# A change to a kernel

A Trainium2 kernel in Tile. Each change is traced through the code before it is run; then its result is given, and at the end why.

## The inputs

From the reference program:

~~~python
D_MODEL = 2048
BATCH = 1
SEQ = 256
DEPTH = 1
HEAD_DIM = 128
MOBA_HEADS = 8
MOBA_BLOCK = 256
MOBA_TOPK = 3
MOBA_Q_CHUNK = 32
SB_HEADS = 8
SB_Q_BLOCK = 128
POOL_WINDOWS = (2, 4, 8, 16)
POOL_GROUPS = len(POOL_WINDOWS)
POOL_GROUP = 256
POOL_WIDTH = POOL_GROUP * POOL_GROUPS
MOBA_WIDTH = MOBA_HEADS * HEAD_DIM
SB_WIDTH = SB_HEADS * HEAD_DIM
N_BRANCH = 3
IN_WIDTH = 3 * MOBA_WIDTH + POOL_WIDTH + 3 * SB_WIDTH + N_BRANCH * D_MODEL
D_FF = -(-8 * D_MODEL // (3 * 256)) * 256
REL_BUCKETS = 32
REL_MAX_EXACT = 16
REL_MAX_DIST = 2048
EPS = 1e-6
NEG = -1e30
kernel_name = "hybrid_moba_pool_stickbreak_block"
_drawn_inputs = setup_inputs
def setup_inputs(seed: int = 0) -> dict:
    key = jax.random.key(seed)
    ks = jax.random.split(key, 16)
    nrm = lambda k, shape, fan: jax.random.normal(k, shape, jnp.float32) * (fan ** -0.5)
    return {
        "x": jax.random.normal(ks[0], (BATCH, SEQ, D_MODEL), jnp.float32),
        "norm_mix": 1.0 + 0.02 * jax.random.normal(ks[1], (DEPTH, D_MODEL), jnp.float32),
        "norm_ffn": 1.0 + 0.02 * jax.random.normal(ks[2], (DEPTH, D_MODEL), jnp.float32),
        "w_in": nrm(ks[3], (DEPTH, D_MODEL, IN_WIDTH), D_MODEL),
        "w_pool": nrm(ks[4], (DEPTH, POOL_GROUPS, POOL_GROUP, POOL_GROUP), POOL_GROUP),
        "pool_scale": 1.0 + 0.02 * jax.random.normal(ks[5], (DEPTH, POOL_WIDTH), jnp.float32),
        "w_br_a": nrm(ks[6], (DEPTH, MOBA_WIDTH, D_MODEL), MOBA_WIDTH),
        "w_br_b": nrm(ks[7], (DEPTH, POOL_WIDTH, D_MODEL), POOL_WIDTH),
        "w_br_c": nrm(ks[8], (DEPTH, SB_WIDTH, D_MODEL), SB_WIDTH),
        "w_out": nrm(ks[9], (DEPTH, D_MODEL, D_MODEL), D_MODEL),
        "w_gate": nrm(ks[10], (DEPTH, D_MODEL, D_FF), D_MODEL),
        "w_up": nrm(ks[11], (DEPTH, D_MODEL, D_FF), D_MODEL),
        "w_down": nrm(ks[12], (DEPTH, D_FF, D_MODEL), D_FF),
        "rel_bias": 0.5 * jax.random.normal(ks[13], (MOBA_HEADS, REL_BUCKETS), jnp.float32),
        "norm_final": 1.0 + 0.02 * jax.random.normal(ks[14], (D_MODEL,), jnp.float32),
    }
def setup_inputs(seed=0):
    import zlib
    import numpy as np
    out = dict(_drawn_inputs(seed))
    spreads = {}
    factors = {'norm_mix': 4.138, 'norm_ffn': 12.543, 'pool_scale': 6.064, 'norm_final': 7.749}
    for name, (base, spread) in spreads.items():
        noise = np.random.default_rng([zlib.crc32(name.encode()), seed]).standard_normal(out[name].shape)
        drawn = base * np.exp(spread * noise) if base else spread * noise
        out[name] = __import__('jax').numpy.asarray(drawn.astype(out[name].dtype))
    for name, factor in factors.items():
        out[name] = (out[name] * factor).astype(out[name].dtype)
    return out
~~~

## The kernel

This version passes the check below. Lines that stand in the diff are not repeated here, as marked.

~~~python
from contextlib import ExitStack
import numpy as np
import concourse.bass as bass
import concourse.tile as tile
from concourse import mybir
from concourse._compat import with_exitstack
from concourse.masks import make_identity
F32 = mybir.dt.float32
F32R = mybir.dt.float32r
AF = mybir.ActivationFunctionType
OP = mybir.AluOpType
AX = mybir.AxisListType
P = 128
D_MODEL = 2048
SEQ = 256
HEAD_DIM = 128
HEADS = 8
WIDTH = HEADS * HEAD_DIM
POOL_WINDOWS = (2, 4, 8, 16)
POOL_GROUP = 256
D_FF = 5632
REL_BUCKETS = 32
REL_MAX_EXACT = 16
REL_MAX_DIST = 2048
EPS = 1e-6
NEG = -1e30
NT = SEQ // P
KT = D_MODEL // P
CH = 512
PARTS = ((0, 6), (6, 11))
def bucket_spans():
    n = np.arange(SEQ)
    nf = np.maximum(n, 1).astype(np.float32)
    large = REL_MAX_EXACT + (
        np.log(nf / REL_MAX_EXACT) / np.float32(np.log(REL_MAX_DIST / REL_MAX_EXACT))
        * (REL_BUCKETS - REL_MAX_EXACT)
    ).astype(np.int32)
    b = np.where(n < REL_MAX_EXACT, n, np.minimum(large, REL_BUCKETS - 1))
    return [(int(v), int(n[b == v].min()), int(n[b == v].max())) for v in np.unique(b)]
@with_exitstack
def trunk(ctx: ExitStack, tc: tile.TileContext, x, norm_mix, norm_ffn, w_in, w_pool, pool_scale,
          w_br_a, w_br_b, w_br_c, w_out, w_gate, w_up, w_down, rel_bias, norm_final, out):
    nc = tc.nc
    x, out = x[0], out[0]
    w_in, w_pool, w_out = w_in[0], w_pool[0], w_out[0]
    w_br = (w_br_a[0], w_br_b[0], w_br_c[0])
# ... lines 47 to 56 stand in the diff
        return f"{s}_{uid[0]}"
# ... lines 58 to 68 stand in the diff
            nc.vector.tensor_tensor(lo, src, f32(hi), OP.subtract)
# ... lines 70 to 79 stand in the diff
    nc.scalar.dma_start(nrows[32:40], pool_scale[0].rearrange("(k p) -> k p", p=P))
    rel = const.tile([HEADS, REL_BUCKETS], F32, name="rel")
    nc.scalar.dma_start(rel, rel_bias)
# ... lines 83 to 187 stand in the diff
            nc.gpsimd.tensor_copy(ext[:, SEQ - 1 - hi:SEQ - lo],
                                  rel[:, b:b + 1].to_broadcast([HEADS, hi - lo + 1]))
        ext_d = dram.tile([HEADS, 384], F32, name="ext_d")
        nc.gpsimd.dma_start(ext_d, ext)
        flipped = slot([HEADS, SEQ])
        nc.gpsimd.dma_start(flipped, bass.AP(tensor=ext_d.tensor, offset=ext_d.offset,
                                             ap=[[1, P], [384, HEADS], [1, SEQ]]))
        swap = const.tile([P, P], F32, name="swap")
# ... lines 196 to 292 stand in the diff
            for many, n in ((first, P + 16), (then, P)):
                b = bands[:, at:at + n]
                at += n
                nc.gpsimd.memset(b, 1.0 / w)
                if many is first:
                    for s in range(w - 1):
                        nc.gpsimd.memset(b[:, s:s + 1], 1.0 / (s + 1))
                nc.gpsimd.affine_select(out=b, in_=b, pattern=[[1, n]], base=0, channel_multiplier=-1,
                                        compare_op=OP.is_ge, fill=0.0)
                nc.gpsimd.affine_select(out=b, in_=b, pattern=[[-1, n]], base=w - 1, channel_multiplier=1,
# ... lines 303 to 318 stand in the diff
                nc.tensor.matmul(ps[:, i, :P + 16], u[:, 0, s], first[c2], start=True, stop=False,
                                 skip_group_check=True)
# ... lines 321 to 330 stand in the diff
                                     start=k == 0, stop=k == 1)
# ... lines 332 to 420 stand in the diff
def kernel(**inputs):
    import concourse.bacc as bacc
    from concourse.bass_utils import run_bass_kernel_spmd
    nc = bacc.Bacc("TRN2", target_bir_lowering=False, num_devices=1)
    arrays, args = {}, []
    for n in _INS:
        a = np.ascontiguousarray(inputs[n])
        arrays[f"in_{n}_dram"] = a
        args.append(nc.dram_tensor(f"in_{n}_dram", a.shape, mybir.dt.from_np(a.dtype), kind="ExternalInput").ap())
    for i, (shape, dtype) in enumerate(_OUTS):
        dt = mybir.dt.from_np(np.dtype(dtype))
        args.append(nc.dram_tensor(f"out_{i}_dram", shape, dt, kind="ExternalOutput").ap())
    with tile.TileContext(nc) as tc:
        trunk(tc, *args)
    r = run_bass_kernel_spmd(nc, [arrays], core_ids=[0])
    return r.results[0]["out_0_dram"]
~~~

## The check

Each version is built for the chip and then run in the instruction-level simulator with its race detector on. The run must end, and the outputs must be finite and agree with the reference within bounds. A version can fail by a data race, a semaphore race, a deadlock, NaN or inf, wrong values, a read of memory that it has not written, or a refusal by the build. The simulator fills memory that was never written with NaN and refuses most reads of bytes that still belong to an earlier tile. Tile gives a tile its slot at its first write; tiles of one tag take their slots in the order in which the code first writes them, while other ready work may be reordered; a deadlock over slots is found when the kernel is built.

## Change 1, to the kernel above

~~~diff
--- before.py
+++ after.py
@@ -47,10 +47,11 @@
     w_gate, w_up, w_down = w_gate[0], w_up[0], w_down[0]
     const = ctx.enter_context(tc.tile_pool(name="const", bufs=1))
     slots = ctx.enter_context(tc.tile_pool(name="slots", bufs=14))
-    wpool = ctx.enter_context(tc.tile_pool(name="wpool", bufs=3))
+    wpool = ctx.enter_context(tc.tile_pool(name="wpool", bufs=4))
     work = ctx.enter_context(tc.tile_pool(name="work", bufs=2))
     psum = ctx.enter_context(tc.tile_pool(name="psum", bufs=4, space=bass.MemoryType.PSUM))
     dram = ctx.enter_context(tc.tile_pool(name="dram", bufs=1, space=bass.MemoryType.DRAM))
+    ctx.enter_context(tc.manual_schedule())
     uid = [0]
     def name(s):
         uid[0] += 1
@@ -58,11 +59,19 @@
     def slot(shape, dt=F32):
         return slots.tile([P] + shape, dt, tag="slot", name=name("slot"))
     def wk():
-        return work.tile([P, CH], F32, tag="wk", name=name("wk"), bufs=5)
+        return work.tile([P, CH], F32, tag="wk", name=name("wk"), bufs=8)
+    def t3():
+        return work.tile([P, 768], F32, tag="t3", name=name("t3"), bufs=4)
     def bank(tag, bufs):
         return psum.tile([P, CH], F32, tag=tag, name=name(tag), bufs=bufs)
+    def tp():
+        return bank("tp", 2)
     def f32(ap):
         return ap.bitcast(F32)
+    def cols(n):
+        return slice(n * CH, (n + 1) * CH)
+    def toks(t):
+        return slice(t * P, (t + 1) * P)
     def split(hi, lo, src, scale=None):
         if scale is None:
             nc.scalar.activation(hi, src, AF.Copy)
@@ -70,10 +79,19 @@
         else:
             nc.scalar.activation(hi, src, AF.Copy, scale=scale)
             nc.vector.scalar_tensor_tensor(lo, src, scale, f32(hi), OP.mult, OP.subtract)
+    def branch():
+        return slot([HEADS, SEQ], F32R), slot([HEADS, SEQ], F32R)
+    class Halves:
+        def __init__(self, n=KT):
+            self.hi = [slot([8, SEQ], F32R) for _ in range(n // 8)]
+            self.lo = [slot([8, SEQ], F32R) for _ in range(n // 8)]
+        def __call__(self, kt):
+            return self.hi[kt // 8][:, kt % 8, :], self.lo[kt // 8][:, kt % 8, :]
     xt = [slot([D_MODEL]) for _ in range(NT)]
-    for c in range(4):
+    def load_x(c):
         for t in range(NT):
-            nc.sync.dma_start(xt[t][:, c * CH:(c + 1) * CH], x[t * P:(t + 1) * P, c * CH:(c + 1) * CH])
+            nc.sync.dma_start(xt[t][:, cols(c)], x[toks(t), cols(c)])
+    load_x(0)
     nrows = const.tile([40, P], F32, name="nrows")
     nc.scalar.dma_start(nrows[0:16], norm_mix[0].rearrange("(k p) -> k p", p=P))
     nc.scalar.dma_start(nrows[16:32], norm_ffn[0].rearrange("(k p) -> k p", p=P))
@@ -83,105 +101,173 @@
     ident = const.tile([P, P], F32, name="ident")
     make_identity(nc, ident)
     ncols = const.tile([P, 40], F32, name="ncols")
-    pt = bank("tp", 2)
+    pt = tp()
     nc.tensor.transpose(pt[:, :40], nrows, ident[:40, :40])
     nc.vector.tensor_copy(ncols, pt[:, :40])
-    eps_t = const.tile([P, 1], F32, name="eps_t")
-    nc.vector.memset(eps_t, EPS)
-    def rstd_of(ss, n, tag):
-        a = const.tile([P, 6], F32, name=name(tag))
-        if n > 1:
-            nc.vector.tensor_reduce(a[:, 0:1], ss, AX.X, OP.add)
-            ss = a[:, 0:1]
-        nc.vector.tensor_scalar(a[:, 1:2], ss, 1.0 / D_MODEL, EPS, OP.mult, OP.add)
-        nc.scalar.activation(a[:, 2:3], a[:, 1:2], AF.Sqrt)
-        nc.vector.reciprocal(a[:, 3:4], a[:, 2:3])
-        r = a[:, 3:4]
-        nc.vector.scalar_tensor_tensor(a[:, 4:5], r, r, a[:, 1:2], OP.mult, OP.mult)
-        nc.vector.tensor_scalar(a[:, 4:5], a[:, 4:5], -0.5, 1.5, OP.mult, OP.add)
-        nc.vector.tensor_mul(a[:, 5:6], r, a[:, 4:5])
-        return a[:, 5:6]
-    def transposed(dst_hi, dst_lo, srcs, scale=None):
-        pt = bank("tp", 2)
+    def rstd_of(a):
+        nc.vector.tensor_reduce(a[:, 4:5], a[:, 0:4], AX.X, OP.add)
+        nc.vector.tensor_scalar(a[:, 5:6], a[:, 4:5], 1.0 / D_MODEL, EPS, OP.mult, OP.add)
+        nc.scalar.activation(a[:, 6:7], a[:, 5:6], AF.Sqrt)
+        r = a[:, 7:8]
+        nc.vector.reciprocal(r, a[:, 6:7])
+        nc.vector.scalar_tensor_tensor(a[:, 8:9], r, r, a[:, 5:6], OP.mult, OP.mult)
+        nc.vector.tensor_scalar(a[:, 8:9], a[:, 8:9], -0.5, 1.5, OP.mult, OP.add)
+        nc.vector.tensor_mul(a[:, 9:10], r, a[:, 8:9])
+    def stat(tag):
+        return [const.tile([P, 10], F32, name=name(tag)) for _ in range(NT)]
+    def square_sum(dst, src):
+        nc.scalar.activation(wk(), src, AF.Square, accum_out=dst)
+    def transposed(dst, srcs, scale=None):
+        pt = tp()
         for t in range(NT):
-            nc.tensor.transpose(pt[:, t * P:(t + 1) * P], srcs[t], ident)
-        split(dst_hi, dst_lo, pt[:, :SEQ], scale)
-    class Halves:
-        def __init__(self, n=KT):
-            self.hi = [slot([8, SEQ], F32R) for _ in range(n // 8)]
-            self.lo = [slot([8, SEQ], F32R) for _ in range(n // 8)]
-        def at(self, kt):
-            return self.hi[kt // 8][:, kt % 8, :], self.lo[kt // 8][:, kt % 8, :]
+            nc.tensor.transpose(pt[:, toks(t)], srcs[t], ident)
+        split(*dst, pt[:, :SEQ], scale)
+    st1, st2, st3 = stat("st1"), stat("st2"), stat("st3")
+    rstd1 = [st1[t][:, 9:10] for t in range(NT)]
+    rstd2 = [st2[t][:, 9:10] for t in range(NT)]
+    rstd3 = [st3[t][:, 9:10] for t in range(NT)]
+    qscale = [const.tile([P, 1], F32, name=name("qs")) for _ in range(NT)]
     xT = Halves()
-    for kt in range(KT):
-        hi, lo = xT.at(kt)
-        transposed(hi, lo, [xt[t][:, kt * P:(kt + 1) * P] for t in range(NT)], ncols[:, kt:kt + 1])
-    rstd1, qscale = [], []
-    for t in range(NT):
-        ss = const.tile([P, 1], F32, name=name("ss"))
-        junk = slot([D_MODEL])
-        nc.scalar.activation(junk, xt[t], AF.Square, accum_out=ss)
-        rstd1.append(rstd_of(ss, 1, "rstd1"))
-        qs = const.tile([P, 1], F32, name=name("qs"))
-        nc.vector.tensor_scalar(qs, rstd1[t], HEAD_DIM ** -0.5, None, OP.mult)
-        qscale.append(qs)
-    def project(lhs, kts, w, row0, col0):
-        acc = [bank("acc", 4) for _ in range(NT)]
-        n = len(kts)
-        quads = [(i, min(4, n - i)) for i in range(0, n, 4)]
-        for i, m in quads:
-            raw = wpool.tile([P, 4, CH], F32, tag="raw", name=name("raw"), bufs=3)
-            src = w[row0 + i * P:row0 + (i + m) * P, col0:col0 + CH]
-            nc.sync.dma_start(raw[:, :m, :], src.rearrange("(j p) c -> p j c", p=P))
-            for h in range(0, m, 2):
-                k = min(2, m - h)
-                whi = wpool.tile([P, 2, CH], F32R, tag="whi", name=name("whi"), bufs=4)
-                wlo = wpool.tile([P, 2, CH], F32R, tag="wlo", name=name("wlo"), bufs=4)
-                split(whi[:, :k, :], wlo[:, :k, :], raw[:, h:h + k, :])
-                for j in range(k):
-                    hi, lo = lhs(kts[i + h + j])
-                    for t in range(NT):
-                        s = slice(t * P, (t + 1) * P)
-                        nc.tensor.matmul(acc[t], hi[:, s], whi[:, j, :], start=i + h + j == 0, stop=False)
-                        nc.tensor.matmul(acc[t], lo[:, s], whi[:, j, :], start=False, stop=False)
-                for j in range(k):
-                    hi, lo = lhs(kts[i + h + j])
-                    for t in range(NT):
-                        s = slice(t * P, (t + 1) * P)
-                        nc.tensor.matmul(acc[t], hi[:, s], wlo[:, j, :], start=False,
-                                         stop=i + h + j == n - 1)
-        return acc
-    def proj_in(col):
-        return project(xT.at, range(KT), w_in, 0, col)
-    def tokens_to_T(dst, acc, scales, c):
-        for t in range(NT):
-            y = wk()
-            nc.scalar.activation(y, acc[t], AF.Copy, scale=scales[t])
-            pt = bank("tp", 2)
-            for j in range(4):
-                nc.tensor.transpose(pt[:, j * P:(j + 1) * P], y[:, j * P:(j + 1) * P], ident)
-            nc.vector.tensor_copy(dst[:, 4 * c:4 * c + 4, t * P:(t + 1) * P],
-                                  pt.rearrange("p (h s) -> p h s", h=4))
-    def qkv(base):
-        qT, kT, v = slot([HEADS, SEQ]), slot([HEADS, SEQ]), slot([NT, WIDTH])
-        for c in range(2):
-            tokens_to_T(qT, proj_in(base + c * CH), qscale, c)
-        for c in range(2):
-            tokens_to_T(kT, proj_in(base + WIDTH + c * CH), rstd1, c)
-        for c in range(2):
-            acc = proj_in(base + 2 * WIDTH + c * CH)
-            for t in range(NT):
-                nc.scalar.activation(v[:, t, c * CH:(c + 1) * CH], acc[t], AF.Copy, scale=rstd1[t])
-        return qT, kT, v
+    def prepare_x(kt):
+        transposed(xT(kt), [xt[t][:, kt * P:(kt + 1) * P] for t in range(NT)], ncols[:, kt:kt + 1])
+    side = []
+    clock = [0]
+    def beside(gen, after=1, lag=2):
+        side.append([clock[0] + after, lag, gen])
+    def step_side():
+        for e in side:
+            if e[0] <= clock[0]:
+                side.remove(e)
+                try:
+                    next(e[2])
+                    e[0] = clock[0] + e[1]
+                    side.append(e)
+                except StopIteration:
+                    pass
+                return True
+        return False
+    def finish_side():
+        while side:
+            clock[0] += 1
+            step_side()
+    class Group:
+        def __init__(self, lhs, kts, w, row0, col0, after, before=None, whole=None, staggered=False):
+            self.lhs, self.kts, self.w, self.row0, self.col0 = lhs, list(kts), w, row0, col0
+            self.after, self.before, self.staggered = after, before, staggered
+            self.raw, self.cut = {}, {}
+    def fetch(g, i, parts=1):
+        if i % 4:
+            return
+        m = 4
+        raw = wpool.tile([P, m, CH], F32, tag="raw", name=name("raw"), bufs=3)
+        r = g.row0 + i * P
+        for p in range(parts):
+            k = m // parts
+            src = g.w[r + p * k * P:r + (p + 1) * k * P, g.col0:g.col0 + CH]
+            nc.sync.dma_start(raw[:, p * k:(p + 1) * k, :], src.rearrange("(j p) c -> p j c", p=P))
+        g.raw[i], g.raw[i + 2] = raw[:, 0:2, :], raw[:, 2:4, :]
+    def cut(g, i):
+        whi = wpool.tile([P, 2, CH], F32R, tag="whi", name=name("whi"))
+        wlo = wpool.tile([P, 2, CH], F32R, tag="wlo", name=name("wlo"))
+        split(whi, wlo, g.raw.pop(i))
+        g.cut[i] = whi, wlo
+    def multiply(g, i, ts=range(NT)):
+        whi, wlo = g.cut[i]
+        n = len(g.kts)
+        if i == 0 and 0 in ts:
+            g.acc = [bank("acc", 4) for _ in range(NT)]
+        lhs = g.lhs()
+        for j in range(2):
+            hi, lo = lhs(g.kts[i + j])
+            for t in ts:
+                nc.tensor.matmul(g.acc[t], hi[:, toks(t)], whi[:, j, :], start=i + j == 0, stop=False)
+                nc.tensor.matmul(g.acc[t], lo[:, toks(t)], whi[:, j, :], start=False, stop=False)
+        for j in range(2):
+            hi, lo = lhs(g.kts[i + j])
+            for t in ts:
+                nc.tensor.matmul(g.acc[t], hi[:, toks(t)], wlo[:, j, :], start=False, stop=i + j == n - 1)
+    def run(groups, startup):
+        units = [(g, i) for g in groups for i in range(0, len(g.kts), 2)]
+        done = {"fetch": 0, "cut": 0}
+        def advance(what, upto):
+            while done[what] < min(upto, len(units)):
+                u = done[what]
+                if what == "fetch":
+                    if u in (2, 4, 6):
+                        load_x(u // 2)
+                    fetch(*units[u], parts=2 if u < 2 else 1)
+                else:
+                    if u < KT // 2:
+                        prepare_x(2 * u)
+                        prepare_x(2 * u + 1)
+                    cut(*units[u])
+                done[what] += 1
+        j = 0
+        while j < len(units):
+            lead = 2 if j < KT // 2 - 2 else 4
+            advance("fetch", j + lead + (4 if j else 2))
+            advance("cut", j + lead)
+            g, i = units[j]
+            if i == 0 and g.before:
+                g.before()
+            if g.staggered and len(g.kts) - i == 8:
+                for t in range(NT):
+                    for k in range(4):
+                        multiply(g, i + 2 * k, [t])
+                    g.after(g.acc, t)
+                return
+            multiply(g, i)
+            if j in startup:
+                startup[j]()
+            if i + 2 == len(g.kts):
+                g.after(g.acc)
+            clock[0] += 1
+            step_side()
+            j += 1
+    def proj_in(col, after, before=None):
+        return Group(lambda: xT, range(KT), w_in, 0, col, after, before)
+    live = {}
+    def heads_T(key, base, c, scales):
+        def before():
+            if c == 0:
+                live[key] = slot([HEADS, SEQ])
+        def turn(ys):
+            for t in range(NT):
+                pt = tp()
+                for j in range(4):
+                    nc.tensor.transpose(pt[:, j * P:(j + 1) * P], ys[t][:, j * P:(j + 1) * P], ident)
+                nc.vector.tensor_copy(live[key][:, 4 * c:4 * c + 4, toks(t)], pt.rearrange("p (h s) -> p h s", h=4))
+                if t == 0:
+                    yield
+        def after(acc):
+            ys = [wk() for _ in range(NT)]
+            for t in range(NT):
+                nc.scalar.activation(ys[t], acc[t], AF.Copy, scale=scales[t])
+            beside(turn(ys), lag=1)
+        return proj_in(base + c * CH, after, before)
+    def tokens(key, base, c, then=None):
+        def before():
+            if c == 0:
+                live[key] = slot([NT, WIDTH])
+        def after(acc):
+            for t in range(NT):
+                nc.scalar.activation(live[key][:, t, cols(c)], acc[t], AF.Copy, scale=rstd1[t])
+            if then:
+                then()
+        return proj_in(base + c * CH, after, before)
+    def qkv(s, base, then):
+        return ([heads_T("q" + s, base, c, qscale) for c in range(2)]
+                + [heads_T("k" + s, base + WIDTH, c, rstd1) for c in range(2)]
+                + [tokens("v" + s, base + 2 * WIDTH, c, then if c else None) for c in range(2)])
     def weighted_values(y, hp, v, pA, pB):
-        py = bank("tp", 2).rearrange("p (h s) -> p h s", h=2)
+        py = tp().rearrange("p (h s) -> p h s", h=2)
         for i in range(2):
             h = 2 * hp + i
             s = slice(h * HEAD_DIM, (h + 1) * HEAD_DIM)
             nc.tensor.matmul(py[:, i, :], v[:, 0, s], pA[i], start=True, stop=False)
             nc.tensor.matmul(py[:, i, P:], v[:, 1, s], pB[i], start=False, stop=True)
         split(y[0][:, 2 * hp:2 * hp + 2, :], y[1][:, 2 * hp:2 * hp + 2, :], py)
-    def make_bias():
+    def bias_rows():
         ext = const.tile([HEADS, 384], F32, name="ext")
         nc.gpsimd.memset(ext, NEG)
         for b, lo, hi in bucket_spans():
@@ -196,97 +282,97 @@
         nc.gpsimd.memset(swap, 0.0)
         nc.gpsimd.affine_select(out=swap, in_=swap, pattern=[[1, P]], base=-(P - 1), channel_multiplier=1,
                                 compare_op=OP.not_equal, fill=1.0)
-        bias = slot([HEADS, SEQ])
+        return flipped, swap
+    def make_bias(flipped, swap):
+        live["bias"] = bias = slot([HEADS, SEQ])
         for hp in range(HEADS // 2):
-            pt = bank("tp", 2)
+            pt = tp()
             nc.tensor.matmul(pt, swap, flipped[:, 2 * hp:2 * hp + 2, :].rearrange("p h c -> p (h c)"),
                              start=True, stop=True)
             nc.vector.tensor_copy(bias[:, 2 * hp:2 * hp + 2, :], pt.rearrange("p (h c) -> p h c", h=2))
-        return bias
-    def block_attention(qT, kT, v, bias, y):
-        for hp in range(HEADS // 2):
-            s1 = bank("s", 2).rearrange("p (h c) -> p h c", h=2)
-            s0 = bank("s", 2)[:, :SEQ].rearrange("p (h c) -> p h c", h=2)
-            for i in range(2):
-                h = 2 * hp + i
-                nc.tensor.matmul(s1[:, i, :], qT[:, h, P:], kT[:, h, :], start=True, stop=True)
-                nc.tensor.matmul(s0[:, i, :], qT[:, h, :P], kT[:, h, :P], start=True, stop=True)
-            hs = slice(2 * hp, 2 * hp + 2)
-            lg = work.tile([P, 2, 384], F32, tag="t3", name=name("lg"), bufs=4)
-            nc.vector.tensor_tensor(lg[:, :, :SEQ], s1, bias[:, hs, :], OP.add)
-            nc.vector.tensor_tensor(lg[:, :, SEQ:], s0, bias[:, hs, P:], OP.add)
-            st = work.tile([P, 3, 4], F32, tag="st", name=name("st"))
-            nc.vector.tensor_reduce(st[:, 0, 0:2], lg[:, :, :SEQ], AX.X, OP.max, negate=True)
-            nc.vector.tensor_reduce(st[:, 0, 2:4], lg[:, :, SEQ:], AX.X, OP.max, negate=True)
-            pr = work.tile([P, 2, 384], F32, tag="t3", name=name("pr"), bufs=4)
-            for j, sl in ((0, slice(0, SEQ)), (2, slice(SEQ, 384))):
-                for i in range(2):
-                    nc.scalar.activation(pr[:, i, sl], lg[:, i, sl], AF.Exp, bias=st[:, 0, j + i:j + i + 1],
-                                         accum_out=st[:, 1, j + i:j + i + 1])
-            nc.vector.reciprocal(st[:, 2, :], st[:, 1, :])
-            for j, sl in ((0, slice(0, SEQ)), (2, slice(SEQ, 384))):
-                for i in range(2):
-                    nc.vector.tensor_scalar(pr[:, i, sl], pr[:, i, sl], st[:, 2, j + i:j + i + 1], None, OP.mult)
-            pA, pB = [], []
-            for i in range(2):
-                pt = bank("s", 2)
-                nc.tensor.transpose(pt[:, 0:P], pr[:, i, SEQ:384], ident)
-                nc.tensor.transpose(pt[:, P:2 * P], pr[:, i, 0:P], ident)
-                nc.tensor.transpose(pt[:, 2 * P:384], pr[:, i, P:2 * P], ident)
-                prT = work.tile([P, 384], F32, tag="prT", name=name("prT"), bufs=2)
-                nc.vector.tensor_copy(prT, pt[:, :384])
-                pA.append(prT[:, :SEQ])
-                pB.append(prT[:, SEQ:])
-            weighted_values(y, hp, v, pA, pB)
+            yield
+    def block_attention(hp):
+        qT, kT, v, bias, y = (live[k] for k in ("qa", "ka", "va", "bias", "ya"))
+        s1 = bank("s", 2).rearrange("p (h c) -> p h c", h=2)
+        s0 = bank("s", 2)[:, :SEQ].rearrange("p (h c) -> p h c", h=2)
+        for i in range(2):
+            h = 2 * hp + i
+            nc.tensor.matmul(s1[:, i, :], qT[:, h, P:], kT[:, h, :], start=True, stop=True)
+            nc.tensor.matmul(s0[:, i, :], qT[:, h, :P], kT[:, h, :P], start=True, stop=True)
+        hs = slice(2 * hp, 2 * hp + 2)
+        pr = t3().rearrange("p (h c) -> p h c", h=2)
+        nc.vector.tensor_tensor(pr[:, :, :SEQ], s1, bias[:, hs, :], OP.add)
+        nc.vector.tensor_tensor(pr[:, :, SEQ:], s0, bias[:, hs, P:], OP.add)
+        st = work.tile([P, 3, 4], F32, tag="st", name=name("st"), bufs=4)
+        nc.vector.tensor_reduce(st[:, 0, 0:2], pr[:, :, :SEQ], AX.X, OP.max, negate=True)
+        nc.vector.tensor_reduce(st[:, 0, 2:4], pr[:, :, SEQ:], AX.X, OP.max, negate=True)
+        parts = [(j + i, pr[:, i, sl]) for j, sl in ((0, slice(0, SEQ)), (2, slice(SEQ, 384))) for i in range(2)]
+        for j, p in parts:
+            nc.scalar.activation(p, p, AF.Exp, bias=st[:, 0, j:j + 1], accum_out=st[:, 1, j:j + 1])
+        yield
+        nc.vector.reciprocal(st[:, 2, :], st[:, 1, :])
+        for j, p in parts:
+            nc.vector.tensor_scalar(p, p, st[:, 2, j:j + 1], None, OP.mult)
+        yield
+        pA, pB = [], []
+        for i in range(2):
+            pt = bank("s", 2)
+            nc.tensor.transpose(pt[:, 0:P], pr[:, i, SEQ:384], ident)
+            nc.tensor.transpose(pt[:, P:2 * P], pr[:, i, 0:P], ident)
+            nc.tensor.transpose(pt[:, 2 * P:384], pr[:, i, P:2 * P], ident)
+            nc.vector.tensor_copy(pr[:, i, :], pt[:, :384])
+            pA.append(pr[:, i, :SEQ])
+            pB.append(pr[:, i, SEQ:])
+        yield
+        weighted_values(y, hp, v, pA, pB)
+    tri = const.tile([P, P], F32, name="tri")
+    full = const.tile([P, P], F32, name="full")
     def stick_constants():
-        tri = const.tile([P, P], F32, name="tri")
         nc.gpsimd.memset(tri, -1.0)
         nc.gpsimd.affine_select(out=tri, in_=tri, pattern=[[-1, P]], base=0, channel_multiplier=1,
                                 compare_op=OP.is_ge, fill=0.0)
-        full = const.tile([P, P], F32, name="full")
         nc.gpsimd.memset(full, -1.0)
-        return tri, full
     def strictly_before(ap):
         nc.gpsimd.affine_select(out=ap, in_=ap, pattern=[[0, 2], [1, P]], base=0, channel_multiplier=-1,
                                 compare_op=OP.is_gt, fill=0.0)
-    def stick_attention(qT, kT, v, tri, full, y):
+    def stick_attention(hp):
+        qT, kT, v, y = (live[k] for k in ("qc", "kc", "vc", "yc"))
+        zA = bank("s", 2)
+        zB = bank("s", 2)[:, :SEQ]
+        zAh = zA.rearrange("p (h t) -> p h t", h=2)
+        zBh = zB.rearrange("p (h t) -> p h t", h=2)
+        for i in range(2):
+            h = 2 * hp + i
+            nc.tensor.matmul(zAh[:, i, :], kT[:, h, :P], qT[:, h, :], start=i == 0, stop=False,
+                             skip_group_check=True)
+            nc.tensor.matmul(zBh[:, i, :], kT[:, h, P:], qT[:, h, P:], start=i == 0, stop=False,
+                             skip_group_check=True)
+        e = t3()
+        eA = e[:, :CH].rearrange("p (h t) -> p h t", h=2)
+        eB = e[:, CH:].rearrange("p (h t) -> p h t", h=2)
+        nc.scalar.activation(e[:, :CH], zA, AF.Abs)
+        nc.scalar.activation(e[:, CH:], zB, AF.Abs)
+        nc.scalar.activation(e, e, AF.Exp, scale=-1.0)
+        nc.scalar.activation(e, e, AF.Ln, bias=1.0)
+        yield
+        nc.vector.scalar_tensor_tensor(e[:, :CH], zA, 0.0, e[:, :CH], OP.max, OP.add)
+        nc.vector.scalar_tensor_tensor(e[:, CH:], zB, 0.0, e[:, CH:], OP.max, OP.add)
+        strictly_before(eA[:, :, :P])
+        strictly_before(eB)
+        yield
+        for i in range(2):
+            nc.tensor.matmul(zAh[:, i, :], tri, eA[:, i, :], start=False, stop=False, skip_group_check=True)
+            nc.tensor.matmul(zAh[:, i, P:], full, eB[:, i, :], start=False, stop=i == 1, skip_group_check=True)
+            nc.tensor.matmul(zBh[:, i, :], tri, eB[:, i, :], start=False, stop=i == 1, skip_group_check=True)
+        nc.scalar.activation(e[:, :CH], zA, AF.Exp)
+        nc.scalar.activation(e[:, CH:], zB, AF.Exp)
+        strictly_before(eA[:, :, :P])
+        strictly_before(eB)
+        yield
+        weighted_values(y, hp, v, [eA[:, i, :] for i in range(2)], [eB[:, i, :] for i in range(2)])
+    def all_stick():
         for hp in range(HEADS // 2):
-            zA = bank("s", 2)
-            zB = bank("s", 2)[:, :SEQ]
-            zAh = zA.rearrange("p (h t) -> p h t", h=2)
-            zBh = zB.rearrange("p (h t) -> p h t", h=2)
-            for i in range(2):
-                h = 2 * hp + i
-                nc.tensor.matmul(zAh[:, i, :], kT[:, h, :P], qT[:, h, :], start=i == 0, stop=False,
-                                 skip_group_check=True)
-                nc.tensor.matmul(zBh[:, i, :], kT[:, h, P:], qT[:, h, P:], start=i == 0, stop=False,
-                                 skip_group_check=True)
-            e = work.tile([P, 768], F32, tag="t3", name=name("sb_e"), bufs=4)
-            sp = work.tile([P, 768], F32, tag="t3", name=name("sb_sp"), bufs=4)
-            nc.scalar.activation(e[:, :CH], zA, AF.Abs)
-            nc.scalar.activation(e[:, CH:], zB, AF.Abs)
-            nc.scalar.activation(e, e, AF.Exp, scale=-1.0)
-            nc.scalar.activation(e, e, AF.Ln, bias=1.0)
-            nc.vector.scalar_tensor_tensor(sp[:, :CH], zA, 0.0, e[:, :CH], OP.max, OP.add)
-            nc.vector.scalar_tensor_tensor(sp[:, CH:], zB, 0.0, e[:, CH:], OP.max, OP.add)
-            spA = sp[:, :CH].rearrange("p (h t) -> p h t", h=2)
-            spB = sp[:, CH:].rearrange("p (h t) -> p h t", h=2)
-            strictly_before(spA[:, :, :P])
-            strictly_before(spB)
-            for i in range(2):
-                nc.tensor.matmul(zAh[:, i, :], tri, spA[:, i, :], start=False, stop=False, skip_group_check=True)
-                nc.tensor.matmul(zAh[:, i, P:], full, spB[:, i, :], start=False, stop=i == 1,
-                                 skip_group_check=True)
-                nc.tensor.matmul(zBh[:, i, :], tri, spB[:, i, :], start=False, stop=i == 1,
-                                 skip_group_check=True)
-            a = work.tile([P, 768], F32, tag="t3", name=name("sb_a"), bufs=4)
-            nc.scalar.activation(a[:, :CH], zA, AF.Exp)
-            nc.scalar.activation(a[:, CH:], zB, AF.Exp)
-            aA = a[:, :CH].rearrange("p (h t) -> p h t", h=2)
-            aB = a[:, CH:].rearrange("p (h t) -> p h t", h=2)
-            strictly_before(aA[:, :, :P])
-            strictly_before(aB)
-            weighted_values(y, hp, v, [aA[:, i, :] for i in range(2)], [aB[:, i, :] for i in range(2)])
+            yield from stick_attention(hp)
     def window_matrices():
         first, then, bands, at = [], [], slot([D_MODEL]), 0
         for w in POOL_WINDOWS:
@@ -303,16 +389,15 @@
                                         compare_op=OP.is_ge, fill=0.0)
                 nc.gpsimd.tensor_tensor(b[:, :P], b[:, :P], ident, OP.subtract)
                 many.append(b)
-        return first, then
-    def pooling(base, y):
-        u = slot([NT, WIDTH])
-        for c in range(2):
-            acc = proj_in(base + c * CH)
-            for t in range(NT):
-                nc.scalar.activation(u[:, t, c * CH:(c + 1) * CH], acc[t], AF.Copy, scale=rstd1[t])
+        live["first"], live["then"] = first, then
+    def pooling():
+        live["yb"] = y = branch()
+        u, first, then = live["u"], live["first"], live["then"]
         pT = slot([HEADS, SEQ])
+        wp = slot([8, POOL_GROUP])
+        nc.sync.dma_start(wp, w_pool.rearrange("g (k p) d -> p (g k) d", p=P))
         for c2 in range(4):
-            ps = bank("tp", 2).rearrange("p (h s) -> p h s", h=2)
+            ps = tp().rearrange("p (h s) -> p h s", h=2)
             for i in range(2):
                 c = 2 * c2 + i
                 s = slice(c * P, (c + 1) * P)
@@ -321,10 +406,9 @@
                 nc.tensor.matmul(ps[:, i, P:], u[:, 1, s], then[c2], start=False, stop=True,
                                  skip_group_check=True)
             nc.vector.tensor_copy(pT[:, 2 * c2:2 * c2 + 2, :], ps)
-        wp = slot([8, POOL_GROUP])
-        nc.sync.dma_start(wp, w_pool.rearrange("g (k p) d -> p (g k) d", p=P))
+            yield
         for g in range(4):
-            ps = bank("tp", 2).rearrange("p (h s) -> p h s", h=2)
+            ps = tp().rearrange("p (h s) -> p h s", h=2)
             for i in range(2):
                 for k in range(2):
                     nc.tensor.matmul(ps[:, i, :], wp[:, 2 * g + k, i * P:(i + 1) * P], pT[:, 2 * g + k, :],
@@ -332,89 +416,155 @@
             for i in range(2):
                 c = 2 * g + i
                 split(y[0][:, c, :], y[1][:, c, :], ps[:, i, :], ncols[:, 32 + c:33 + c])
-    def branch():
-        return slot([HEADS, SEQ], F32R), slot([HEADS, SEQ], F32R)
-    first, then = window_matrices()
-    tri, full = stick_constants()
-    a_qkv = qkv(0)
-    bias = make_bias()
-    ya = branch()
-    block_attention(*a_qkv, bias, ya)
-    yb = branch()
-    pooling(3 * WIDTH, yb)
-    c_qkv = qkv(4 * WIDTH)
-    yc = branch()
-    stick_attention(*c_qkv, tri, full, yc)
-    mT = Halves()
+            yield
+    def start_block():
+        live["ya"] = branch()
+        for hp in range(HEADS // 2):
+            beside(block_attention(hp), after=1 + hp, lag=3)
+    def start_pooling():
+        beside(pooling(), lag=1)
+    def start_stick():
+        live["yc"] = branch()
+        beside(all_stick(), lag=1)
+    mT, h, hT = [], [], []
+    gates, m = {}, {}
+    def gate(n, b):
+        def after(acc):
+            gates[b] = g = [wk() for _ in range(NT)]
+            for t in range(NT):
+                nc.scalar.activation(g[t], acc[t], AF.Sigmoid, scale=rstd1[t])
+        return proj_in(7 * WIDTH + b * D_MODEL + n * CH, after)
+    def br(n, b):
+        key = ("ya", "yb", "yc")[b]
+        def lhs():
+            y = live[key]
+            return lambda kt: (y[0][:, kt, :], y[1][:, kt, :])
+        def before():
+            if n == 0:
+                finish_side()
+                if b == 0:
+                    mT.append(Halves())
+        def turn(m):
+            for j in range(4):
+                transposed(mT[0](4 * n + j), [m[t][:, j * P:(j + 1) * P] for t in range(NT)])
+                if j % 2:
+                    yield
+        def after(acc):
+            for t in range(NT):
+                g = gates[b][t]
+                if b == 0:
+                    m[t] = work.tile([P, CH], F32, tag="m", name=name("m"), bufs=2)
+                    nc.vector.tensor_mul(m[t], acc[t], g)
+                else:
+                    nc.vector.tensor_mul(g, acc[t], g)
+                    nc.vector.tensor_add(m[t], m[t], g)
+            if b == 2:
+                beside(turn(dict(m)), lag=1)
+        return Group(lhs, range(HEADS), w_br[b], 0, n * CH, after, before)
+    def output(n):
+        xr = []
+        def before():
+            if n == 0:
+                h.extend(slot([D_MODEL]) for _ in range(NT))
+                hT.append(Halves())
+            for t in range(NT):
+                xr.append(wk())
+                nc.sync.dma_start(xr[t], x[toks(t), cols(n)])
+        def turn():
+            for j in range(4):
+                kt = 4 * n + j
+                transposed(hT[0](kt), [h[t][:, kt * P:(kt + 1) * P] for t in range(NT)], ncols[:, 16 + kt:17 + kt])
+                if j % 2:
+                    yield
+        def after(acc):
+            for t in range(NT):
+                nc.vector.tensor_add(h[t][:, cols(n)], acc[t], xr[t])
+                square_sum(st2[t][:, n:n + 1], h[t][:, cols(n)])
+            beside(turn(), lag=1)
+            if n == 3:
+                for t in range(NT):
+                    rstd_of(st2[t])
+        return Group(lambda: mT[0], range(KT), w_out, 0, n * CH, after, before)
+    act, sg = {}, {}
+    gf = []
+    def load_gf():
+        gf.append(slot([D_MODEL]))
+        nc.sync.dma_start(gf[0], bass.AP(tensor=norm_final.tensor, offset=norm_final.offset,
+                                         ap=[[0, P], [1, D_MODEL]]))
+    def ff_gate(f):
+        def after(acc):
+            for t in range(NT):
+                sg[t] = wk()
+                nc.scalar.activation(sg[t], acc[t], AF.Silu, scale=rstd2[t])
+        return Group(lambda: hT[0], range(KT), w_gate, 0, f * CH, after)
+    def ff_up(f):
+        def turn(a):
+            for j in range(4):
+                transposed((act[f][:, j, :], act[f][:, 4 + j, :]), [a[t][:, j * P:(j + 1) * P] for t in range(NT)])
+                if j % 2:
+                    yield
+        def after(acc):
+            act[f] = slot([8, SEQ], F32R)
+            for t in range(NT):
+                nc.vector.scalar_tensor_tensor(sg[t], acc[t], rstd2[t], sg[t], OP.mult, OP.mult)
+            beside(turn(dict(sg)), lag=1)
+        return Group(lambda: hT[0], range(KT), w_up, 0, f * CH, after)
+    def down(part, n):
+        f0, f1 = PARTS[part]
+        last = part == len(PARTS) - 1
+        cs = cols(n)
+        def lhs():
+            return lambda kt: (act[kt // 4][:, kt % 4, :], act[kt // 4][:, 4 + kt % 4, :])
+        def before():
+            if part == 0 and n == 0:
+                load_gf()
+        def after(acc, *t):
+            for t in t or range(NT):
+                nc.vector.tensor_add(h[t][:, cs], acc[t], h[t][:, cs])
+                if last:
+                    square_sum(st3[t][:, n:n + 1], h[t][:, cs])
+                    if n < 3:
+                        nc.vector.tensor_mul(h[t][:, cs], h[t][:, cs], gf[0][:, cs])
+                    else:
+                        final_norm(t)
+        return Group(lhs, range(4 * f0, 4 * f1), w_down, f0 * CH, n * CH, after, before, staggered=last and n == 3)
+    def final_norm(t):
+        rstd_of(st3[t])
+        r = rstd3[t]
+        for n in (3, 1, 2, 0):
+            hn = h[t][:, cols(n)]
+            if n == 3:
+                nc.vector.scalar_tensor_tensor(hn, hn, r, gf[0][:, cols(n)], OP.mult, OP.mult)
+            elif n == 0:
+                nc.vector.tensor_scalar(hn, hn, r, None, OP.mult)
+            else:
+                nc.scalar.activation(hn, hn, AF.Copy, scale=r)
+            nc.sync.dma_start(out[toks(t), cols(n)], hn)
+    groups = qkv("a", 0, start_block)
+    groups += [tokens("u", 3 * WIDTH, c, start_pooling if c else None) for c in range(2)]
+    groups += qkv("c", 4 * WIDTH, start_stick)
     for n in range(D_MODEL // CH):
-        m = [work.tile([P, CH], F32, tag="m", name=name("m"), bufs=3) for _ in range(NT)]
-        for b, y in enumerate((ya, yb, yc)):
-            acc = proj_in(7 * WIDTH + b * D_MODEL + n * CH)
-            g = [wk() for _ in range(NT)]
-            for t in range(NT):
-                nc.scalar.activation(g[t], acc[t], AF.Sigmoid, scale=rstd1[t])
-            acc = project(lambda kt: (y[0][:, kt, :], y[1][:, kt, :]), range(HEADS), w_br[b], 0, n * CH)
-            for t in range(NT):
-                if b == 0:
-                    nc.vector.tensor_mul(m[t], acc[t], g[t])
-                else:
-                    nc.vector.tensor_mul(g[t], acc[t], g[t])
-                    nc.vector.tensor_add(m[t], m[t], g[t])
-        for j in range(4):
-            hi, lo = mT.at(4 * n + j)
-            transposed(hi, lo, [m[t][:, j * P:(j + 1) * P] for t in range(NT)])
-    h = [slot([D_MODEL]) for _ in range(NT)]
-    ss2 = [const.tile([P, 4], F32, name=name("ss2")) for _ in range(NT)]
-    hT = Halves()
-    for n in range(D_MODEL // CH):
-        cs = slice(n * CH, (n + 1) * CH)
-        acc = project(mT.at, range(KT), w_out, 0, n * CH)
+        groups += [gate(n, b) for b in range(3)] + [br(n, b) for b in range(3)]
+    groups += [output(n) for n in range(D_MODEL // CH)]
+    for part, (f0, f1) in enumerate(PARTS):
+        for f in range(f0, f1):
+            groups += [ff_gate(f), ff_up(f)]
+        groups += [down(part, n) for n in range(D_MODEL // CH)]
+    def first_norm():
         for t in range(NT):
-            xr = wk()
-            nc.sync.dma_start(xr, x[t * P:(t + 1) * P, cs])
-            nc.vector.tensor_add(h[t][:, cs], acc[t], xr)
-            junk = wk()
-            nc.scalar.activation(junk, h[t][:, cs], AF.Square, accum_out=ss2[t][:, n:n + 1])
-        for j in range(4):
-            kt = 4 * n + j
-            hi, lo = hT.at(kt)
-            transposed(hi, lo, [h[t][:, kt * P:(kt + 1) * P] for t in range(NT)], ncols[:, 16 + kt:17 + kt])
-    rstd2 = [rstd_of(ss2[t], 4, "rstd2") for t in range(NT)]
-    gf = slot([D_MODEL])
-    nc.sync.dma_start(gf, bass.AP(tensor=norm_final.tensor, offset=norm_final.offset, ap=[[0, P], [1, D_MODEL]]))
-    ss3 = [const.tile([P, 4], F32, name=name("ss3")) for _ in range(NT)]
-    for part, (f0, f1) in enumerate(PARTS):
-        act = {}
-        for f in range(f0, f1):
-            acc = project(hT.at, range(KT), w_gate, 0, f * CH)
-            sg = [wk() for _ in range(NT)]
-            for t in range(NT):
-                nc.scalar.activation(sg[t], acc[t], AF.Silu, scale=rstd2[t])
-            acc = project(hT.at, range(KT), w_up, 0, f * CH)
-            act[f] = slot([8, SEQ], F32R)
-            for t in range(NT):
-                nc.vector.scalar_tensor_tensor(sg[t], acc[t], rstd2[t], sg[t], OP.mult, OP.mult)
-            for j in range(4):
-                transposed(act[f][:, j, :], act[f][:, 4 + j, :], [sg[t][:, j * P:(j + 1) * P] for t in range(NT)])
-        for n in range(D_MODEL // CH):
-            cs = slice(n * CH, (n + 1) * CH)
-            acc = project(lambda kt: (act[kt // 4][:, kt % 4, :], act[kt // 4][:, 4 + kt % 4, :]),
-                          range(4 * f0, 4 * f1), w_down, f0 * CH, n * CH)
-            for t in range(NT):
-                nc.vector.tensor_add(h[t][:, cs], acc[t], h[t][:, cs])
-                if part == len(PARTS) - 1:
-                    junk = wk()
-                    nc.scalar.activation(junk, h[t][:, cs], AF.Square, accum_out=ss3[t][:, n:n + 1])
-                    nc.vector.tensor_mul(h[t][:, cs], h[t][:, cs], gf[:, cs])
-    for t in range(NT):
-        r = rstd_of(ss3[t], 4, "rstd3")
-        for n in range(D_MODEL // CH):
-            cs = slice(n * CH, (n + 1) * CH)
-            if n % 2:
-                nc.scalar.activation(h[t][:, cs], h[t][:, cs], AF.Copy, scale=r)
-            else:
-                nc.vector.tensor_scalar(h[t][:, cs], h[t][:, cs], r, None, OP.mult)
-            (nc.sync if n % 2 else nc.scalar).dma_start(out[t * P:(t + 1) * P, cs], h[t][:, cs])
+            rstd_of(st1[t])
+            nc.vector.tensor_scalar(qscale[t], rstd1[t], HEAD_DIM ** -0.5, None, OP.mult)
+    def squares(c):
+        for t in range(NT):
+            square_sum(st1[t][:, c:c + 1], xt[t][:, cols(c)])
+        if c == 3:
+            first_norm()
+    startup = {c + 3: (lambda c=c: squares(c)) for c in range(4)}
+    flipped, swap = bias_rows()
+    stick_constants()
+    beside(make_bias(flipped, swap), after=10, lag=2)
+    beside((window_matrices() for _ in range(1)), after=14)
+    run(groups, startup)
 _INS = ["x", "norm_mix", "norm_ffn", "w_in", "w_pool", "pool_scale", "w_br_a", "w_br_b", "w_br_c",
         "w_out", "w_gate", "w_up", "w_down", "rel_bias", "norm_final"]
 _OUTS = [((1, SEQ, D_MODEL), "float32")]
~~~

### Trace

**Step 1. The hunks in order.**
- Pools: `wpool` default `bufs` goes from 3 to 4; `tc.manual_schedule()` is entered.
- - Helpers: `wk` has 8 buffers, `t3` 4, `tp()` wraps bank tag `tp` (2); `cols`, `toks` and `Halves.__call__` are added, and `branch` is moved up.
- Loads of `x` are split by column group in `load_x(c)`.
- Statistics move into `[P,10]` tiles; `eps_t` goes.
- `project` becomes `fetch`, `cut`, `multiply` and `run`, with generators queued by `beside`.
- Attention and stick phases become generators that work in place in one `t3` tile. `prT`, `sp` and `a` go.
- - Gates, branches, output and feed-forward become `Group`s, pooling a generator, and the final norm a function called from the `after` of `down`; `m` has 2 buffers; the last group is staggered.

**Step 2. SBUF bytes per partition.** Slots 14×8192 = 114688. `raw` 3×8192 = 24576; `whi` and `wlo` 4×4096 each = 32768. `wk` 8×2048 = 16384; `t3` 4×3072 = 12288; `m` 2×2048 = 4096. These give 204800. Constants, rounded to 32 bytes: `nrows` 512, `rel` 128, `ident` 512, `ncols` 160, six stats 384, `qs` 64, `tri` and `full` 1024, `ext` 1536, `swap` 512, together 4832. The four `st` tiles add 256. The total is 209888. The Trainium skill's SBUF page leaves about 208 KiB, so about 2,900 bytes remain. PSUM is tp 2 + acc 4 + s 2 = 8 banks.

**Step 3. Start of `run`.** At j=0 the lead is 2: units 0..3 are fetched and 0..1 cut. `load_x(1)` runs at u=2, ahead of `prepare_x(4)` at cut 2, which reads columns 512 onward. `load_x(3)` runs at u=6, before `prepare_x(12)`. Each cut u prepares kt 2u and 2u+1, and `multiply` of unit u follows that cut. `squares(0..3)` run at j=3..6, and `first_norm` follows at j=6. The first reader of `qscale` is `after` at j=7. All four columns read by `tensor_reduce(a[:, 4:5], a[:, 0:4]...)` are written by then.

**Step 4. Can three `raw` buffers block the sync queue?** In steady state at odd j, cuts have reached units below j+3 and the new raw is for j+7. The live pairs start at j+3, j+5 and j+7, which is three. At j=6 the lead jumps from 2 to 4. Fetch has reached units below 11 and cuts units below 7. The raw for unit 12 is then issued while raws 6, 8 and 10 are held, and raw 6 still awaits cut 7, written later in the code. The sync queue stops there. Cut 7 needs raw 6 and `prepare_x(14)`, `prepare_x(15)`; their loads were issued on sync earlier. ACT, DVE and PE have nothing before cut 7 that needs a DMA behind raw 12. With a queue per engine there is no cycle. A build that placed instructions strictly one by one in code order could stall here; how `manual_schedule` places them is not shown, so a risk remains.

**Step 5. `whi` and `wlo`.** At j, cuts reach j+3 and units j..j+3 are live, four of four. At j=6, cut 9 takes the place of unit 5, whose multiplies were issued at j=5. In the staggered end, len−i = 8 gives i=12 of 20, and units 12, 14, 16, 18 are precisely the four cut.

**Step 6. Slots until attention.** `xt` 2, `flipped` 1, `xT` 4 make 7. `xt` ends at j=6. Later `xT` 4, `qa`, `ka`, `va`, `bias`, `bands`, `ya` 2 and `u` make 12. `make_bias` runs at clocks 10, 12, 14, 16 and onward, interleaved with short turns, long before attention. `va` ends at clock 47; four generators of four steps fill clocks 48..63 without a gap, since each is due again after 3 ticks. Pooling first steps at clock 64.

**Step 7. Slots from pooling on.** `xT` 4, `bands`, `u`, `ya` 2, `wp`, `pT`, `yb` 2 and `qc` make 13. Pooling ends at clock 72 and the first `qc` turn steps at 73. Stick holds `xT` 4, `ya`, `yb`, `yc` 6 and `qc`, `kc`, `vc` 3, which is 13. `finish_side()` in `br(0,0)` closes stick before `mT`; then 4+6+4 = 14 of 14. Output holds `mT` 4, `h` 2, `hT` 4. Feed-forward holds `h` 2, `hT` 4, `act` 6, and `gf` makes 13. Part two writes `act[6]` only after `down(0,3)` has issued its reads of part one.

**Step 8. Generators against consumers.** Could a matmul be issued before its operand's writer? After `output(3)`, kt 12..13 of `hT` are written after that unit and 14..15 after the next; `ff_gate(0)` reads kt 12 six units in. `mT` for n=3 has the same margin in `output(0)`. `act[5]` is kt 20..23, read by `down(0,0)` at i=20, with the turn finished after two ticks. `act[10]` is kt 40..43, at i=16 of the last part. Copies `dict(m)` and `dict(sg)` pin the right tiles.

**Step 9. Block attention in place.** `pr` is read by the three transposes into `pt`, then `tensor_copy(pr[:, i, :], pt[:, :384])` overwrites it; Tile's history orders that WAR. The layout s0, first half, second half matches the old `prT`. Four generators hold four `t3` tiles. No `s` bank is held over a yield, so two banks suffice.

**Step 10. Stick banks.** `zA` and `zB` stay live over yields, but `all_stick` runs one pair at a time and block attention is finished, so nothing else claims tag `s`. The Trainium skill's PSUM page says `first_mm` clears bits of the whole bank. Only i=0 starts, i=1 overwrites clear bits, and the later `tri` and `full` products accumulate. Vector and scalar reads leave the bits alone. `e` is rewritten by Exp after the `tri` and `full` matmuls that read it, a tracked WAR.

**Step 11. `wk` and `m`.** Three gates hold 6 of 8 `wk`. The next n takes 7 and 8, then those freed by `br(n,*)`, already issued. In output, two `xr` and two junk tiles fit. `m` for n+1 is written after three gates and one branch, when the turn for n has long ended.

**Step 12. Final norm.** In the last part the order is add, square, multiply by `gf` for n<3. For n=3, `final_norm(t)` reduces four columns that are all written for that t, then applies r and `gf` to n=3 and only r to the others. Each `out` DMA follows its write. `for t in t or range(NT)` evaluates the tuple before rebinding it.

**Step 13. Weighing.** No missing producer, race or wrong index was found. The riskiest new access is the DMA into the raw for unit 12 at j=6; `cut(*units[u])` for u=7 sits on other queues and frees it. The forecast is a pass, with a deadlock found at build as the main alternative.

Verdict before the run: it passes the check (chance of passing: 76 in 100).

### Result

The version passed the check.

## Why change 1 passed

A near version deadlocked:

~~~text
DeadlockException: Deadlock detected!
Tile prT_258_1518 (needed by I-1519, InstTensorCopy from kernel.py::324) is waiting for a slot of tag 'prT' of pool 'work' (bufs=2); all of that tag's slots are held by prT_250_1488, prT_252_1494.
Tile s_264_1544 (needed by I-1545, InstMatmult from kernel.py::320) is waiting for a slot of tag 's' of pool 'psum' (bufs=2); all of that tag's slots are held by s_257_1514, s_259_1520.
Tile whi_275_1586 (needed by I-1588, InstActivation from kernel.py::77) is waiting for a slot of tag 'whi' of pool 'wpool' (bufs=4); all of that tag's slots are held by whi_247_1466, whi_253_1496, whi_262_1528, whi_268_1556.
[cut]
~~~

From that version to this one:

~~~diff
--- before.py
+++ after.py
@@ -60,5 +60,5 @@
         return slots.tile([P] + shape, dt, tag="slot", name=name("slot"))
     def wk():
-        return work.tile([P, CH], F32, tag="wk", name=name("wk"), bufs=7)
+        return work.tile([P, CH], F32, tag="wk", name=name("wk"), bufs=8)
     def t3():
         return work.tile([P, 768], F32, tag="t3", name=name("t3"), bufs=4)
@@ -321,8 +321,7 @@
             nc.tensor.transpose(pt[:, P:2 * P], pr[:, i, 0:P], ident)
             nc.tensor.transpose(pt[:, 2 * P:384], pr[:, i, P:2 * P], ident)
-            prT = work.tile([P, 384], F32, tag="prT", name=name("prT"), bufs=2)
-            nc.vector.tensor_copy(prT, pt[:, :384])
-            pA.append(prT[:, :SEQ])
-            pB.append(prT[:, SEQ:])
+            nc.vector.tensor_copy(pr[:, i, :], pt[:, :384])
+            pA.append(pr[:, i, :SEQ])
+            pB.append(pr[:, i, SEQ:])
         yield
         weighted_values(y, hp, v, pA, pB)
~~~

The place most likely to break is `block_attention`, whose third stage builds transposed probabilities that `weighted_values` reads only after a `yield`. `start_block` queues four such generators with `lag=3`. `step_side` advances one per tick, so the third stages run at clocks 56 to 59 and the fourth at 60 to 63. Eight transposed halves are live before the first is consumed.

The near version put each half in a `prT` tile, with two slots. The message shows `prT_258` waiting while `prT_250` and `prT_252` hold both, likely the first pair's. Their reader, hp 0's `weighted_values`, comes on the tensor queue after later pairs' transposes. One of these waits for an `s` bank, held by `s_257` and `s_259` until copies into `prT` can run: a cycle. `whi_275` likely waits as a consequence.

Here `nc.vector.tensor_copy(pr[:, i, :], pt[:, :384])` writes back into the pair's own `t3` tile. `bufs=4` covers four pairs, and each `s` bank is freed without a new slot. The message gives which tiles wait and which hold the slots; the order of reader and transposes on the tensor queue is read from the code. The `wk` rise from 7 to 8 is likely not the cure; alone it is not run.

On a chip. No chip run of this version is shown, and a pass in the simulator leaves that open.

The trace in hindsight. Step 9 decided it: "Four generators hold four `t3` tiles. No `s` bank is held over a yield", together with that step's copy back into `pr`, closes exactly the cycle of the near version, and step 6's clocks 48 to 63 recount correctly as four generators of four stages. One detail of step 6 is false: `make_bias` does not step at clocks 14 and 16. The `window_matrices` generator stands before it in `side` and takes both ticks, so the four `make_bias` writes fall at clocks 10, 12, 15 and 17. That is still long before attention, so the conclusion holds. Step 2's 209888 bytes, about 2,900 under the limit, and step 7's 14 of 14 slots also recount. Step 4 left one point to a guess, how `manual_schedule` places the raw for unit 12 while raws 6, 8 and 10 are held; the passing build settles that doubt for this kernel.

To carry over. When phases become interleaved generators under a manual schedule, count for every tag the tiles held across a `yield` by all generators at once, and compare with its `bufs`. Check too that no reader freeing them sits behind an instruction on its own queue that waits for such a slot.
